# A change to a kernel

A Trainium2 kernel in raw Bass. Each change is traced through the code before it is run; then its result is given, and at the end why.

## The inputs

From the reference program:

~~~python
D_MODEL = 1024
BATCH = 1
SEQ = 512
DEPTH = 2
HEAD_DIM = 128
RET_HEADS = 4
MOBA_HEADS = 4
FOX_HEADS = 8
RET_WIDTH = RET_HEADS * HEAD_DIM
MOBA_WIDTH = MOBA_HEADS * HEAD_DIM
FOX_WIDTH = FOX_HEADS * HEAD_DIM
RET_CHUNK = 128
MOBA_BLOCK = 256
MOBA_TOPK = 3
MOBA_Q_CHUNK = 32
FOX_Q_BLOCK = 128
N_REL_BUCKETS = 32
REL_MAX_DISTANCE = 128
ROPE_BASE = 10000.0
RMS_EPS = 1e-6
GN_EPS = 1e-5
NEG = -1e30
FFN_HIDDEN = ((8 * D_MODEL + 3 * 256 - 1) // (3 * 256)) * 256
N_EVEN = (DEPTH + 1) // 2
N_ODD = DEPTH // 2
EVEN_IN = 4 * RET_WIDTH + 3 * MOBA_WIDTH
ODD_IN = 3 * FOX_WIDTH + FOX_HEADS
kernel_name = "hybrid_retention_moba_fox_block"
_drawn_inputs = setup_inputs
def setup_inputs(seed: int = 0) -> dict:
    key = jax.random.key(seed)
    ks = jax.random.split(key, 15)
    f32 = jnp.float32
    def w(k, shape, fan_in):
        return jax.random.normal(k, shape, f32) * (fan_in ** -0.5)
    def gain(k, shape):
        return 1.0 + 0.05 * jax.random.normal(k, shape, f32)
    return {
        "x": jax.random.normal(ks[0], (BATCH, SEQ, D_MODEL), f32),
        "rel_bias": 0.5 * jax.random.normal(ks[1], (N_REL_BUCKETS, MOBA_HEADS), f32),
        "norm_mix_pre": gain(ks[2], (DEPTH, D_MODEL)),
        "norm_mix_post": gain(ks[3], (DEPTH, D_MODEL)),
        "norm_ffn_pre": gain(ks[4], (DEPTH, D_MODEL)),
        "norm_ffn_post": gain(ks[5], (DEPTH, D_MODEL)),
        "even_w_in": w(ks[6], (N_EVEN, D_MODEL, EVEN_IN), D_MODEL),
        "even_gn": gain(ks[7], (N_EVEN, RET_WIDTH)),
        "even_w_out": w(ks[8], (N_EVEN, RET_WIDTH + MOBA_WIDTH, D_MODEL), RET_WIDTH + MOBA_WIDTH),
        "odd_w_in": w(ks[9], (N_ODD, D_MODEL, ODD_IN), D_MODEL),
        "odd_b_forget": 2.0 + 0.5 * jax.random.normal(ks[10], (N_ODD, FOX_HEADS), f32),
        "odd_w_out": w(ks[11], (N_ODD, FOX_WIDTH, D_MODEL), FOX_WIDTH),
        "ffn_w_in": w(ks[12], (DEPTH, D_MODEL, 2 * FFN_HIDDEN), D_MODEL),
        "ffn_w_out": w(ks[13], (DEPTH, FFN_HIDDEN, D_MODEL), FFN_HIDDEN),
    }
def setup_inputs(seed=0):
    import zlib
    import numpy as np
    out = dict(_drawn_inputs(seed))
    spreads = {}
    factors = {}
    for name, (base, spread) in spreads.items():
        noise = np.random.default_rng([zlib.crc32(name.encode()), seed]).standard_normal(out[name].shape)
        drawn = base * np.exp(spread * noise) if base else spread * noise
        out[name] = __import__('jax').numpy.asarray(drawn.astype(out[name].dtype))
    for name, factor in factors.items():
        out[name] = (out[name] * factor).astype(out[name].dtype)
    return out
~~~

## The kernel

This version passes the check below. Parts that the changes do not touch are left out, as marked.

~~~python
from contextlib import ExitStack
import numpy as np
import concourse.bass as bass
from concourse import mybir
F32 = mybir.dt.float32
F32R = mybir.dt.float32r
BF16 = mybir.dt.bfloat16
ALU = mybir.AluOpType
ACT = mybir.ActivationFunctionType
AX_X = mybir.AxisListType.X
P = 128
SEQ, DIM, HEAD = 512, 1024, 128
TILES = SEQ // P
KT = DIM // P
RET, MOBA, FOX = 4, 4, 8
HIDDEN = 2816
FT = HIDDEN // P
BUCKETS = 32
MOBA_BLOCK, MOBA_TOPK = 256, 3
assert SEQ // MOBA_BLOCK <= MOBA_TOPK
NEG = -1e30
RMS_EPS, GN_EPS = 1e-6, 1e-5
# ... lines 23 to 28 stand in the diff
QK0 = 0
RV0 = QK0 + 2 * (RET + MOBA)
RG0 = RV0 + 4
MV0 = RG0 + 4
OUT0 = MV0 + 4
FIN0 = OUT0 + 8
FOUT0 = FIN0 + 2 * FT
QK1 = FOUT0 + FT
GATE1 = QK1 + 2 * FOX
# ... lines 38 to 43 left out
def build(nc, x_in, weights, norms, gn_gain, rel_bias, forget_bias, ident_in, mask_in, decay_in,
# ... lines 45 to 47 left out
    bias_rows = nc.dram_tensor("bias_rows", [MOBA, P, DIFFS], F32, kind="Internal")
    with ExitStack() as ctx:
# ... lines 50 to 57 left out
        ret_qk = arena("ret_qk", [P, 2 * RET, SEQ], 0)
        moba_qk = arena("moba_qk", [P, 2 * MOBA, SEQ], 16)
        ret_v = arena("ret_v", [P, TILES, RET * HEAD], 32)
        moba_v = arena("moba_v", [P, TILES, MOBA * HEAD], 40)
        ret_gate = arena("ret_gate", [P, TILES, RET * HEAD], 48)
        decay = arena("decay", [P, RET, SEQ], 56)
        rel = arena("rel", [P, MOBA, SEQ], 64)
        gn = arena("gn", [P, RET * HEAD], 72)
# ... lines 66 to 70 left out
        rel_table = arena("rel_table", [P, MOBA], 86)
        fox_qk = arena("fox_qk", [P, 2 * FOX, SEQ], 0)
        fox_v = arena("fox_v", [P, TILES, FOX * HEAD], 32)
        minus_f = arena("minus_f", [P, FOX, SEQ], 48)
        select = arena("select", [P, FOX * P], 64)
        select_r = arena("select_r", [P, FOX * P], 68, F32R)
# ... lines 77 to 81 left out
        x = sb("x", [P, TILES, DIM])
        h_hi = sb("h_hi", [P, KT, SEQ], F32R)
        h_lo = sb("h_lo", [P, KT, SEQ], F32R)
# ... lines 85 to 89 left out
        gain_post = sb("gain_post", [P, DIM])
        gain_pre = sb("gain_pre", [P, DIM])
        ret_y_rows = nc.alloc_sbuf_tensor_at("ret_y_rows", [P, RET, SEQ], F32, offset=gains_at)
        work = sb("work", [P, 4, SEQ])
        squares = sb("squares", [P, DIM], BF16)
        ident = sb("ident", [P, P])
        masks = sb("masks", [P, 2 * P], BF16)
# ... lines 97 to 99 left out
        gn_mean, gn_sum, gn_rstd = (sb(n, [P, 4 * RET]) for n in ("gn_mean", "gn_sum", "gn_rstd"))
        units = TILES * (MOBA + FOX)
        minus_max, row_sum, row_rec = (sb(n, [P, units]) for n in ("minus_max", "row_sum", "row_rec"))
        forget_b = sb("forget_b", [P, 1])
        ps = ctx.enter_context(nc.psum_tensor("ps", [P, 8, SEQ], F32))
        raw_landed = [sem(f"raw_landed{i}") for i in range(RING)]
        hi_done, lo_done, chunk_used = sem("hi_done"), sem("lo_done"), sem("chunk_used")
# ... lines 107 to 117 left out
        moba_v_done, moba_v_read = sem("moba_v_done"), sem("moba_v_read")
        v_done, fox_v_read = sem("v_done"), sem("fox_v_read")
# ... lines 120 to 123 left out
        ret_scored, ret_decayed, ret_out, ret_centred, ret_summed, ret_rstd, ret_normed, ret_y = (
            sem(n) for n in ("ret_scored", "ret_decayed", "ret_out", "ret_centred", "ret_summed",
                             "ret_rstd", "ret_normed", "ret_y"))
        scored, logits, exped, probs, probs_turned, probs_t_ready = (
            sem(n) for n in ("scored", "logits", "exped", "probs", "probs_turned", "probs_t_ready"))
        head_done, head_hi, head_ready = sem("head_done"), sem("head_hi"), sem("head_ready")
# ... lines 130 to 135 left out
        def cols(t, n=1):
            return slice(t * P, (t + n) * P)
        @block.sync
        def _(sp):
# ... lines 140 to 153 left out
            with nc.sync.Fori(1, groups) as g:
                for i in range(RING):
                    sp.wait_ge(chunk_used, g * RING + (i + 1 - RING))
                    sp.dma_start(w_raw[:, i], weights[g * RING + i]).then_inc(raw_landed[i], 16)
            for c in range(groups * RING, N_CHUNKS):
                sp.wait_ge(chunk_used, c + 1 - RING)
                sp.dma_start(w_raw[:, c % RING], weights[c]).then_inc(raw_landed[c % RING], 16)
            for t in range(TILES):
                sp.wait_ge(x_updated, 4 * 3 + t + 1)
                part = slice(0, SEQ if t == TILES - 1 else DIM)
                sp.dma_start(out_tiles[t][:, part], x[:, t, part]).then_inc(stored, 16)
            sp.wait_ge(stored, 16 * (TILES + 1))
        @block.gpsimd
        def _(pool):
# ... lines 168 to 188 left out
            def post_rstds(b, t):
                q = 4 * (b - 1) + t
                if b:
                    pool.wait_ge(post_summed, q + 1)
                    rstd(rstd_post[:, q:q + 1], sum_post[:, q:q + 1], DIM, RMS_EPS, post_rstd)
            def pre_rstds(b, t):
                q = 4 * b + t
                if b < 4:
                    pool.wait_ge(pre_summed, q + 1)
                    rstd(rstd_pre[:, q:q + 1], sum_pre[:, q:q + 1], DIM, RMS_EPS, pre_rstd)
# ... lines 199 to 215 left out
            lows(AHEAD, OUT0 + 3)
# ... lines 217 to 220 left out
            for h in range(RET):
                pool.wait_ge(ret_summed, TILES * (h + 1))
                rstd(gn_rstd[:, 4 * h:4 * h + 4], gn_sum[:, 4 * h:4 * h + 4], HEAD, GN_EPS, ret_rstd)
                y = ret_y_rows[:, h, :].rearrange("p (t d) -> p t d", d=HEAD)
                pool.wait_ge(ret_normed, h + 1)
                nc.gpsimd.tensor_tensor(y, y, ret_gate[:, :, h * HEAD:(h + 1) * HEAD], ALU.mult).then_inc(ret_y, 1)
            at = OUT0 + 3
            for b in range(1, 4):
                if b == 3:
                    lows(at, GATE1)
                    parts = w_hi[:, GATE1 % RING, :].rearrange("p (k m) -> p k m", m=P)
                    raw = w_raw[:, GATE1 % RING, :].rearrange("p (k m) -> p k m", m=P)
                    pool.wait_ge(hi_done, GATE1 + 1)
                    nc.gpsimd.tensor_tensor(parts[:, :, 32:32 + FOX], raw[:, :, 0:FOX],
                                            parts[:, :, 0:FOX].bitcast(F32), ALU.subtract).then_inc(lo_done, 1)
# ... lines 236 to 248 left out
        def _(act):
# ... lines 250 to 254 left out
            def high(c, group=0):
                act.wait_ge(raw_landed[c % RING], group * 16 + 16 * (c // RING + 1))
                nc.scalar.activation(w_hi[:, c % RING], w_raw[:, c % RING], ACT.Copy).then_inc(hi_done, 1)
            def highs(c0, c1):
                n = (c1 - c0) // RING
                if n > 1:
                    with nc.scalar.Fori(0, n) as g:
                        for i in range(RING):
                            high(c0 + i, g)
                    c0 += n * RING
                for c in range(c0, c1):
                    high(c)
            def sum_post_squares(b, t):
# ... lines 268 to 270 left out
                else:
                    act.wait_ge(chunk_used, AFTER[b])
# ... lines 273 to 279 left out
            def sum_pre_squares(b, t):
# ... lines 281 to 287 left out
                elif t:
# ... lines 289 to 291 left out
            def turned_high(b, t):
                act.wait_ge(h_turned, 4 * b + t + 1)
                nc.scalar.activation(h_hi[:, :, cols(t)],
                                     ps[:, 2 * t:2 * t + 2, :].rearrange("p a (k s) -> p (a k) s", s=P),
                                     ACT.Copy).then_inc(h_hi_done, 1)
            def boundary(b):
# ... lines 298 to 305 left out
                if b == 0:
                    high(0)
# ... lines 308 to 310 left out
                if b == 0:
                    high(1)
                    high(2)
                sums(2, False, True)
                if b == 0:
                    high(3)
# ... lines 317 to 322 left out
                    act.dma_start(gain_pre[:], norms[b + 1, 0].partition_broadcast(P)).then_inc(gain_pre_landed, 16)
                if 0 < b < 4:
                    act.wait_ge(x_updated, 4 * b)
                    act.dma_start(gain_post[:], norms[b, 1].partition_broadcast(P)).then_inc(gain_post_landed, 16)
# ... lines 327 to 333 stand in the diff
                        u, i = unit0 + n, QUERY_ORDER[n % TILES]
                        act.wait_ge(logits, u + 1)
                        nc.scalar.activation(work[:, n % 4, 0:(i + 1) * P], work[:, n % 4, 0:(i + 1) * P],
                                             ACT.Exp, bias=minus_max[:, u:u + 1], scale=-1.0,
                                             accum_out=row_sum[:, u:u + 1]).then_inc(exped, 1)
                    m = n - 3
                    if 0 <= m < n_units:
# ... lines 341 to 347 stand in the diff
                                             ps[:, 4 + 2 * (u % 2), 0:(i + 1) * P].rearrange("p (j q) -> p j q", q=P),
# ... lines 349 to 355 stand in the diff
                def pair(p, gate_bank, group=0, step=0):
                    at = group * step
                    c = c0 + 2 * p
                    high(c + AHEAD + 2, group)
                    high(c + AHEAD + 3, group)
                    act.wait_ge(chunk_used, group * RING + (c + 2))
                    if tile0 + p >= 2:
                        act.wait_ge(product_done, at + (tile0 + p - 1))
                    nc.scalar.activation(work[:, p % 2, :], ps[:, gate_bank, :], ACT.Silu).then_inc(silu_done, 1)
                    act.wait_ge(product_done, at + (tile0 + p + 1))
                    nc.scalar.activation(prod_hi[:, at + p, :] if step else prod_hi[:, p, :],
                                         work[:, 2 + p % 2, :], ACT.Copy).then_inc(product_hi, 1)
                high(c0 + AHEAD)
                high(c0 + AHEAD + 1)
# ... lines 370 to 374 left out
            act.dma_start(ident[:], ident_in).then_inc(ident_landed, 16)
# ... lines 376 to 379 left out
            act.dma_start(masks[:], mask_in).then_inc(tables_landed, 16)
            act.dma_start(forget_b[0:FOX, :], forget_bias).then_inc(tables_landed, 16)
            highs(QK0 + AHEAD, QK0 + 12)
            act.wait_ge(rel_copied, 1)
            act.dma_start(bias_rows.ap(), bias_row[0:MOBA, :].unsqueeze(1).to_broadcast([MOBA, P, DIFFS])).then_inc(rel_stored, 16)
            highs(QK0 + 12, RV0 + 4)
            act.wait_ge(rel_stored, 16)
            act.dma_start(rel[:], bass.AP(bias_rows, P - 1, [[DIFFS - 1, P], [P * DIFFS, MOBA], [1, SEQ]])).then_inc(rel_landed, 16)
            highs(RV0 + 4, OUT0 + 3)
# ... lines 389 to 394 stand in the diff
                    n = TILES * h + t
                    if n:
                        act.wait_ge(ret_summed, n)
                    nc.scalar.activation(squares[:, 0:P], ret_y_rows[:, h, cols(t)], ACT.Square,
                                         accum_out=gn_sum[:, n:n + 1]).then_inc(ret_summed, 1)
            def copy_moba_v(t):
                if t < TILES - 1:
# ... lines 402 to 424 stand in the diff
            highs(FOUT0 + AHEAD + 2, QK1 + AHEAD)
            boundary(2)
            act.dma_start(select[0:FOX, :], select_in).then_inc(select_landed, 16)
            highs(QK1 + AHEAD, GATE1 + 7)
            act.wait_ge(forget_logit, 1)
            own(nc.scalar.activation(gate_work[0:FOX, 3, :], gate_work[0:FOX, 2, :], ACT.Exp))
            nc.scalar.activation(gate_work[0:FOX, 2, :], gate_work[0:FOX, 3, :], ACT.Ln, bias=1.0).then_inc(forget_log, 1)
            highs(GATE1 + 7, OUT1 + 6)
            def copy_v(*tiles):
                for t in tiles:
                    if t < TILES - 1:
                        act.wait_ge(v_done, t + 1)
# ... lines 437 to 443 stand in the diff
            highs(FOUT1 + AHEAD + 2, N_CHUNKS)
            def last_mean_square(half):
                act.wait_ge(chunk_used, N_CHUNKS if half else FOUT1 + FT // 2)
                if half:
# ... lines 448 to 450 left out
                nc.scalar.activation(squares[:, 0:SEQ], ps[:, 6 + half, :], ACT.Square, scale=DIM ** -0.5,
# ... lines 452 to 457 left out
            act.dma_start(out_tiles[TILES - 1][:, SEQ:DIM], x[:, TILES - 1, SEQ:DIM]).then_inc(stored, 16)
        @block.vector
        def _(vec):
# ... lines 461 to 465 left out
            def post(b, t):
                q = 4 * (b - 1) + t
                row = work[:, 2 * (t % 2):2 * (t % 2) + 2, :].rearrange("p a s -> p (a s)")
# ... lines 469 to 478 left out
            def pre(b, t):
                q = 4 * b + t
                row = work[:, 2 * (t % 2):2 * (t % 2) + 2, :].rearrange("p a s -> p (a s)")
# ... lines 482 to 485 left out
                elif t >= 2:
# ... lines 487 to 490 left out
            def turned_low(b, t):
                vec.wait_ge(h_hi_done, 4 * b + t + 1)
                nc.vector.tensor_tensor(
                    h_lo[:, :, cols(t)], ps[:, 2 * t:2 * t + 2, :].rearrange("p a (k s) -> p (a k) s", s=P),
                    h_hi[:, :, cols(t)].bitcast(F32), ALU.subtract).then_inc(h_ready, 1)
            def boundary(b):
# ... lines 497 to 511 left out
                if b == 0:
                    vec.wait_ge(rel_rows_done, 2)
                    nc.vector.tensor_copy(bias_row[0:MOBA, :].rearrange("h (a s) -> h a s", a=2),
                                          ps[0:MOBA, 6:8, 0:DIFFS // 2]).then_inc(rel_copied, 1)
# ... lines 516 to 523 left out
            def evacuate(to, bank, scale=None):
                if scale is None:
                    ins = nc.vector.tensor_copy(to, ps[:, bank, :])
                else:
                    ins = nc.vector.tensor_scalar(to, ps[:, bank, :], scale, None, ALU.mult)
                ins.then_inc(evacuated, 1)
            def head_low(hd):
# ... lines 531 to 537 stand in the diff
                        u, h, i = unit0 + n, n // TILES, QUERY_ORDER[n % TILES]
                        vec.wait_ge(scored, u + 1)
# ... lines 540 to 546 stand in the diff
                    if 0 <= m < n_units:
                        u, i = unit0 + m, QUERY_ORDER[m % TILES]
                        vec.wait_ge(exped, u + 1)
                        own(nc.vector.reciprocal(row_rec[:, u:u + 1], row_sum[:, u:u + 1]))
                        nc.vector.tensor_scalar(work[:, m % 4, 0:(i + 1) * P], work[:, m % 4, 0:(i + 1) * P],
# ... lines 552 to 558 stand in the diff
                def pair(p, up_bank, group=0, step=0):
                    at = group * step
                    vec.wait_ge(silu_done, at + (tile0 + p + 1))
                    if tile0 + p >= 2:
                        vec.wait_ge(product_ready, at + (tile0 + p - 1))
                    nc.vector.tensor_tensor(work[:, 2 + p % 2, :], work[:, p % 2, :], ps[:, up_bank, :],
# ... lines 565 to 567 left out
                    nc.vector.tensor_tensor(prod_lo[:, tile, :], work[:, 2 + p % 2, :],
# ... lines 569 to 576 left out
            for i in range(2 * RET):
                vec.wait_ge(chunk_used, QK0 + i + 1)
                to, bank = ret_qk[:, i, :], ps[:, i % 4, :]
                nc.vector.tensor_tensor(to, bank, rotary[:, 0, :], ALU.mult).then_inc(turned_parts, 1)
# ... lines 581 to 588 left out
            for i in range(2 * MOBA):
                vec.wait_ge(chunk_used, QK0 + 2 * RET + i + 1)
                evacuate(moba_qk[:, i, :], i % 4, SCALE if i < MOBA else None)
            vec.wait_ge(chunk_used, RG0)
# ... lines 593 to 596 left out
            def decays(h):
                for j in range(TILES):
# ... lines 599 to 601 left out
                    nc.vector.tensor_tensor(probs_t[:, h % 2, j, 0:SEQ - j * P], ps[:, j, 0:SEQ - j * P],
                                            decay[:, h, 0:SEQ - j * P], ALU.mult).then_inc(ret_decayed, 1)
            def by_tile(row):
                return row.rearrange("p (t d) -> p t d", d=HEAD)
            def centre(h):
                bank, mean = by_tile(ps[:, 4 + 2 * (h % 2), :]), gn_mean[:, 4 * h:4 * h + 4]
                vec.wait_ge(ret_out, h + 1)
                own(nc.vector.tensor_reduce(mean, bank, AX_X, ALU.add))
                own(nc.vector.tensor_scalar(mean, mean, 1.0 / HEAD, None, ALU.mult))
                nc.vector.tensor_tensor(by_tile(ret_y_rows[:, h, :]), bank, mean.unsqueeze(2).to_broadcast([P, TILES, HEAD]),
                                        ALU.subtract).then_inc(ret_centred, 1)
            def norm(h):
                y = by_tile(ret_y_rows[:, h, :])
                vec.wait_ge(ret_rstd, h + 1)
                vec.wait_ge(ret_centred, h + 1)
                nc.vector.tensor_tensor(
                    y, y, gn_rstd[:, 4 * h:4 * h + 4].unsqueeze(2).to_broadcast([P, TILES, HEAD]),
                    ALU.mult).then_inc(ret_normed, 1)
            for h in range(RET):
                decays(h)
                if h:
# ... lines 623 to 631 stand in the diff
            first = 2 * (RET + MOBA) + TILES
            for scale, g0 in ((SCALE, 0), (None, FOX // 4)):
                with nc.vector.Fori(g0, g0 + FOX // 4) as g:
                    for i in range(4):
                        vec.wait_ge(chunk_used, g * 4 + (QK1 + i + 1))
                        evacuate(fox_qk[:, g * 4 + i, :], i, scale)
            vec.wait_ge(select_landed, 16)
            nc.vector.tensor_copy(select_r[0:FOX, :], select[0:FOX, :]).then_inc(select_ready, 1)
            z, low, neg, one, total = (gate_work[0:FOX, n, :] for n in range(5))
            vec.wait_ge(chunk_used, GATE1 + 1)
            own(nc.vector.tensor_scalar(z, ps[0:FOX, 4, :], forget_b[0:FOX, :], None, ALU.add))
            own(nc.vector.tensor_copy(low, ps[32:32 + FOX, 4, :]))
# ... lines 644 to 651 left out
            own(nc.vector.tensor_copy(f_hi[0:FOX, :], total))
            nc.vector.tensor_tensor(f_lo[0:FOX, :], total, f_hi[0:FOX, :].bitcast(F32), ALU.subtract).then_inc(f_ready, 1)
            vec.wait_ge(chunk_used, V1 + 4)
            for t in range(TILES):
                evacuate(fox_v[:, t, 0:SEQ], t)
# ... lines 657 to 663 stand in the diff
            for t in range(TILES - 1):
                post(4, t)
            vec.wait_ge(x_updated, 14)
            for half in range(2):
                at = slice(half * SEQ, (half + 1) * SEQ)
                vec.wait_ge(last_summed, half + 1)
                own(nc.vector.tensor_tensor(work[:, 2 + half, :], ps[:, 6 + half, :], gain_post[:, at], ALU.mult))
            vec.wait_ge(post_rstd, 16)
            for half in range(2):
                at = slice(half * SEQ, (half + 1) * SEQ)
                nc.vector.scalar_tensor_tensor(
                    out=x[:, TILES - 1, at], in0=work[:, 2 + half, :], scalar=rstd_post[:, 15:16],
                    in1=x[:, TILES - 1, at], op0=ALU.mult, op1=ALU.add).then_inc(x_updated, 1)
        @block.tensor
        def _(pe):
            mm = nc.tensor.matmul
            def exact(to, held, moved, start, stop):
                mm(to, held[0], moved[0], start=start, stop=False)
                mm(to, held[0], moved[1], start=False, stop=False)
                return mm(to, held[1], moved[0], start=False, stop=stop)
            def column_chunk(c, bank, at=slice(0, SEQ)):
                for k in range(KT):
                    last = exact(ps[:, bank, at], [w[:, c % RING, cols(k)] for w in (w_hi, w_lo)],
                                 [h[:, k, at] for h in (h_hi, h_lo)], k == 0, k == KT - 1)
                return last
            def row_chunk(c, k0, n_k, banks, tiles=range(TILES), source=(h_hi, h_lo), done=None):
                for kk in range(2):
                    k = k0 + kk
                    for t in tiles:
                        last = exact(ps[:, banks[t], :], [s[:, k, cols(t)] for s in source],
                                     [w[:, c % RING, kk * SEQ:(kk + 1) * SEQ] for w in (w_hi, w_lo)],
                                     k == 0, k == n_k - 1)
                        if done is not None and k == n_k - 1 and t < TILES - 1:
                            last.then_inc(done, 1)
                return last
            def turn(b, t):
# ... lines 700 to 702 left out
                for k in range(KT):
                    last = nc.tensor.transpose(ps[:, 2 * t + k // 4, cols(k % 4)],
                                               work[:, 2 * (t % 2) + k // 4, cols(k % 4)], ident[:])
                last.then_inc(h_turned, 1)
            def first_columns(b):
# ... lines 708 to 716 left out
                for i in range(AHEAD):
                    column_chunk(c0 + i, i, slice(SEQ // 2, SEQ)).then_inc(chunk_used, 1)
            def rows(c0, n, n_k, banks, source=(h_hi, h_lo), ready=None, k0=0):
                for i in range(n):
# ... lines 721 to 723 left out
                    row_chunk(c0 + i, k0 + 2 * i, n_k, banks, source=source).then_inc(chunk_used, 1)
            def last_rows(b, k0, n_k, banks, source=(h_hi, h_lo)):
                c0 = AFTER[b] - 4
                for t in range(TILES):
                    for i in range(4):
# ... lines 729 to 732 left out
                        last = row_chunk(c0 + i, k0 + 2 * i, n_k, banks, (t,), source)
                        if t == TILES - 1:
                            last.then_inc(chunk_used, 1)
                        elif i == 3:
                            last.then_inc(y_done, 1)
            halves = [[2 * t + half for t in range(TILES)] for half in range(2)]
            def filler(heads, unit0, c0):
                def tile(t):
                    if t == 0:
                        pe.wait_ge(logits, unit0 + TILES * heads)
                        pe.wait_ge(lo_done, c0 + 1)
                    row_chunk(c0, 0, KT, halves[0], (t,))
                last = TILES * heads
                return {last + 1: lambda: tile(0), last + 2: lambda: tile(1)}
            def project_out(b, c0, head0):
                def ready(k):
                    pe.wait_ge(head_ready, head0 + k + 1)
                row_chunk(c0, 0, KT, halves[0], (2, 3)).then_inc(chunk_used, 1)
                rows(c0 + 1, 3, KT, halves[0], ready=ready, k0=2)
                last_rows(b, 0, KT, halves[1])
            def ffn(b, c_in, c_out, tile0):
                first_columns(b)
                with nc.tensor.Fori(0, (2 * FT - AHEAD) // RING) as g:
                    for i in range(RING):
# ... lines 757 to 759 left out
                        column_chunk((c_in + AHEAD + i) % RING, 2 * (i % 4) + 1).then_inc(chunk_used, 1)
                def ready(k):
                    pe.wait_ge(product_ready, tile0 + k + 1)
                source = (prod_hi, prod_lo)
# ... lines 764 to 784 stand in the diff
                        continue
                    m = n - 3
                    if 0 <= m < n_units:
                        u, i = unit0 + m, QUERY_ORDER[m % TILES]
                        pe.wait_ge(probs, u + 1)
                        if u >= 2:
                            pe.wait_ge(probs_t_ready, u - 1)
                            if masked and m < 2:
                                pe.wait_ge(fox_v_read, m + 1)
                        else:
                            pe.wait_ge(ret_centred, RET - 1 + u)
                        for j in range(i + 1):
                            last = nc.tensor.transpose(ps[:, 4 + 2 * (u % 2), cols(j)],
                                                       work[:, m % 4, cols(j)], ident[:])
# ... lines 799 to 805 stand in the diff
                        if hd == KT:
                            pe.wait_ge(fox_v_read, TILES)
                        for j in range(TILES):
                            last = mm(ps[:, 5 + 2 * (hd % 2), j * P:SEQ], v[:, j, h * HEAD:(h + 1) * HEAD],
                                      probs_t[:, h % 2, j, j * P:SEQ], start=j == 0, stop=j == TILES - 1)
                        last.then_inc(head_done, 1)
                    if n in also:
                        also[n]()
            pe.wait_ge(ident_landed, 16)
            def warm(n):
                for _ in range(n):
                    mm(ps[:, 7, 0:P], ident[:], ident[:], start=True, stop=True)
# ... lines 818 to 822 left out
            for half in range(2):
                mm(ps[0:MOBA, 6 + half, 0:DIFFS // 2], rel_table[0:BUCKETS + 1, :],
# ... lines 825 to 827 left out
            for c in range(QK0 + AHEAD, RV0):
                pe.wait_ge(evacuated, c - QK0 - 3)
                pe.wait_ge(lo_done, c + 1)
                column_chunk(c, (c - QK0) % 4).then_inc(chunk_used, 1)
            rows(RV0, 4, KT, [4, 5, 6, 7])
            pe.wait_ge(evacuated, RV0)
            rows(RG0, 4, KT, [0, 1, 2, 3])
            pe.wait_ge(evacuated, RV0 + TILES)
            def moba_values(t):
                if t >= 2:
                    pe.wait_ge(moba_v_read, t - 1)
                for i in range(4):
# ... lines 840 to 849 stand in the diff
                        pe.wait_ge(ret_decayed, 4 * (h - 1) + j + 1)
                    else:
                        pe.wait_ge(gate_done, j + 1)
                    mm(ps[:, j, 0:SEQ - j * P], ret_qk[:, RET + h, cols(j)], ret_qk[:, h, j * P:SEQ],
                       start=True, stop=True).then_inc(ret_scored, 1)
            def ret_output(h):
                pe.wait_ge(ret_decayed, 4 * h + 4)
                if h >= 2:
                    pe.wait_ge(ret_centred, h - 1)
                for i in range(TILES):
                    for j in range(i + 1):
                        last = mm(ps[:, 4 + 2 * (h % 2), cols(i)], probs_t[:, h % 2, j, cols(i - j)],
                                  ret_v[:, j, h * HEAD:(h + 1) * HEAD], start=j == 0, stop=j == i)
# ... lines 863 to 874 stand in the diff
            ret_scores(1)
            ret_output(0)
            ret_scores(2)
            ret_output(1)
            moba_values(1)
            ret_scores(3)
            ret_output(2)
# ... lines 882 to 890 stand in the diff
            first = 2 * (RET + MOBA) + TILES
            first_columns(2)
            for c in range(QK1 + AHEAD, GATE1):
                pe.wait_ge(evacuated, first + c - QK1 - 3)
                pe.wait_ge(lo_done, c + 1)
                column_chunk(c, (c - QK1) % 4).then_inc(chunk_used, 1)
            pe.wait_ge(lo_done, GATE1 + 1)
            for k in range(KT):
                mm(ps[:, 4, :], w_hi[:, GATE1 % RING, cols(k)], h_hi[:, k, :], start=k == 0, stop=False)
                last = mm(ps[:, 4, :], w_hi[:, GATE1 % RING, cols(k)], h_lo[:, k, :], start=False, stop=k == KT - 1)
            last.then_inc(chunk_used, 1)
            pe.wait_ge(evacuated, first + 2 * FOX)
            rows(V1, 4, KT, [0, 1, 2, 3])
            pe.wait_ge(f_ready, 1)
            pe.wait_ge(select_ready, 1)
            def spread(h):
                pe.wait_ge(evacuated, first + 2 * FOX + h + 1)
                mm(ps[:, h % TILES, :], select_r[0:FOX, cols(h)], f_hi[0:FOX, :], start=True, stop=False)
# ... lines 909 to 915 stand in the diff
                for h in ((0, 1), (2, 3), (4, 5, 6, 7))[i]:
                    spread(h)
            fox(0)
            pe.wait_ge(lo_done, V1 + 8)
            row_chunk(V1 + 7, 6, KT, [4, 5, 6, 7], done=v_done).then_inc(chunk_used, 1)
            fox(1)
            project_out(3, OUT1, KT)
            ffn(3, FIN1, FOUT1, FT)
def constants():
    f32 = np.float32
    ident = np.eye(P, dtype=f32)
    mask = np.where(np.arange(P)[None, :] > np.arange(P)[:, None], NEG, 0.0)
    gap = np.arange(SEQ)[None, :] - np.arange(P)[:, None]
    log_g = np.log1p(-(2.0 ** (-5.0 - np.arange(RET))))
    decay = np.where(gap[:, None, :] >= 0, np.exp(log_g[None, :, None] * np.maximum(gap, 0)[:, None, :]), 0.0)
    inv = np.power(f32(10000.0), -np.arange(0, HEAD, 2, dtype=f32) / f32(HEAD)).astype(f32)
    angle = (np.arange(SEQ, dtype=f32)[None, :] * inv[:, None]).astype(f32).astype(np.float64)
    cos, sin = np.cos(angle), np.sin(angle)
    rotary = np.stack([np.concatenate([cos, cos]), np.concatenate([sin, -sin])], axis=1)
    rel = SEQ - 1 - np.arange(DIFFS)
    n = np.maximum(rel, 0)
    exact = BUCKETS // 2
    large = exact + (np.log(np.maximum(n, 1).astype(f32) / exact) / np.log(128 / exact)
                     * (BUCKETS - exact)).astype(np.int32)
    bucket = np.where(n < exact, n, np.minimum(large, BUCKETS - 1))
    onehot = np.zeros((BUCKETS + 1, DIFFS), f32)
    onehot[bucket, np.arange(DIFFS)] = rel >= 0
    onehot[BUCKETS] = np.where(rel < 0, NEG, 0.0)
    select = -np.repeat(np.eye(FOX, dtype=f32), P, axis=1)
    return ident, mask, (decay * SCALE).astype(f32), rotary.astype(f32), onehot, select
def column_chunks(w):
    n = w.shape[1] // P
    return w.reshape(KT, P, n, P).transpose(2, 1, 0, 3).reshape(n, P, KT * P)
# ... lines 949 to 954 stand in the diff
def kernel(x, rel_bias, norm_mix_pre, norm_mix_post, norm_ffn_pre, norm_ffn_post, even_w_in, even_gn,
           even_w_out, odd_w_in, odd_b_forget, odd_w_out, ffn_w_in, ffn_w_out):
    import concourse.bacc as bacc
    from concourse.bass_utils import run_bass_kernel_spmd
    import ml_dtypes
    a = np.asarray
    even, odd = a(even_w_in)[0], a(odd_w_in)[0]
    ffn_in, ffn_out = a(ffn_w_in), a(ffn_w_out)
    rw, mw, fw = RET * HEAD, MOBA * HEAD, FOX * HEAD
    q_and_k = np.concatenate([even[:, :2 * rw], even[:, 4 * rw:4 * rw + 2 * mw]], axis=1)
# ... lines 965 to 971 stand in the diff
        *ffn_chunks(ffn_in[1], ffn_out[1]),
    ])
    assert stream.shape == (N_CHUNKS, P, CHUNK)
    pre = [a(norm_mix_pre)[0], a(norm_ffn_pre)[0], a(norm_mix_pre)[1], a(norm_ffn_pre)[1]]
    post = [a(norm_mix_post)[0], a(norm_ffn_post)[0], a(norm_mix_post)[1], a(norm_ffn_post)[1]]
    ident, mask, decay, rotary, onehot, select = constants()
    arrays = {
        "x_in": a(x)[0],
        "weights": stream,
        "norms": np.stack([np.stack(pre), np.stack(post)], axis=1),
        "gn_gain": a(even_gn)[0],
        "rel_bias": np.concatenate([a(rel_bias), np.ones((1, MOBA), np.float32)]),
        "forget_bias": a(odd_b_forget)[0][:, None],
        "ident_in": ident,
        "mask_in": np.concatenate([ident, mask], axis=1).astype(ml_dtypes.bfloat16),
# ... lines 987 to 992 left out
    arrays = {n: np.ascontiguousarray(v) for n, v in arrays.items()}
    args = {n: nc.dram_tensor(n, v.shape, mybir.dt.from_np(v.dtype), kind="ExternalInput").ap()
            for n, v in arrays.items()}
    out = nc.dram_tensor("out", (SEQ, DIM), F32, kind="ExternalOutput").ap()
    build(nc, **args, out=out)
    result = run_bass_kernel_spmd(nc, [arrays], core_ids=[0])
    return result.results[0]["out"].reshape(1, SEQ, DIM)
~~~

## The check

Each version is built for the chip and then run in the instruction-level simulator with its race detector on. The run must end, and the outputs must be finite and agree with the reference within bounds. A version can fail by a data race, a semaphore race, a deadlock, NaN or inf, wrong values, a read of memory that it has not written, or a refusal by the build. The simulator fills memory that was never written with NaN and refuses most reads of bytes that still belong to an earlier tile. The race detector takes semaphore waits and drains, with what follows from them, as order. Queue order serves between TensorE's matmuls and transposes, except in the row-tile case below; on another engine it does not order a compute instruction's write after an earlier compute instruction's read, whatever the distance. It also counts as data races, when nothing orders them, two engines on one PSUM bank and 32-partition quadrant, reads included; two matmuls from different row tiles of one tiling mode into one bank and quadrant; and two Pool instructions in which different Q7 cores both read or both write the same 16 partitions, the cores being counted from each operand's start partition. A wait on an engine's compute instruction covers its earlier compute instructions. Most reads of SBUF or PSUM bytes last written under another tensor's name are refused, padding included.

## Change 1, to the kernel above

~~~diff
--- before.py
+++ after.py
@@ -23,6 +23,10 @@
 SCALE = HEAD ** -0.5
 DIFFS = SEQ + P
 QUERY_ORDER = (3, 0, 2, 1)
+RET_PLACE = (0, 1, 3, 5)
+MOBA_PLACE = (2, 4, 6, 7)
+FOX_PLACE = tuple(range(KT, KT + FOX))
+MOBA_BANKS, FOX_BANKS = (1, 2, 3), (0, 1, 2, 3)
 RING = 8
 AHEAD = 4
 CHUNK = 1024
@@ -327,7 +331,7 @@
             def head_high(hd):
                 act.wait_ge(head_done, hd + 1)
                 nc.scalar.activation(h_hi[:, hd % KT, :], ps[:, 5 + 2 * (hd % 2), :], ACT.Copy).then_inc(head_hi, 1)
-            def attention(heads, unit0, head0, also={}):
+            def attention(heads, unit0, places, also={}):
                 n_units = TILES * heads
                 for n in range(n_units + 7):
                     if n < n_units:
@@ -341,7 +345,7 @@
                         h, i, u = m // TILES, QUERY_ORDER[m % TILES], unit0 + m
                         act.wait_ge(probs_turned, u + 1)
                         if h >= 2:
-                            act.wait_ge(head_done, head0 + h - 1)
+                            act.wait_ge(head_done, places[h - 2] + 1)
                         elif unit0 == 0:
                             act.wait_ge(ret_out, RET - 1 + h)
                         nc.scalar.activation(probs_t[:, h % 2, 0:i + 1, cols(i)],
@@ -349,7 +353,7 @@
                                              ACT.Copy).then_inc(probs_t_ready, 1)
                     m = n - 6
                     if m >= 0 and m % TILES == 3:
-                        head_high(head0 + m // TILES)
+                        head_high(places[m // TILES])
                     if n in also:
                         also[n]()
             def ffn(c0, tile0):
@@ -389,6 +393,7 @@
             act.wait_ge(chunk_used, MV0)
             for t in range(TILES):
                 nc.scalar.activation(ret_gate[:, t, :], ps[:, t, :], ACT.Silu).then_inc(gate_done, 1)
+            high(OUT0 + 3)
             def squares_of(h):
                 act.wait_ge(ret_centred, h + 1)
                 for t in range(TILES):
@@ -402,23 +407,21 @@
                     act.wait_ge(moba_v_done, t + 1)
                 else:
                     act.wait_ge(chunk_used, OUT0)
-                nc.scalar.activation(moba_v[:, t, :], ps[:, 5 + 2 * (t % 2), :], ACT.Copy).then_inc(moba_v_read, 1)
+                bank = 0 if t == TILES - 1 else 5 + 2 * (t % 2)
+                nc.scalar.activation(moba_v[:, t, :], ps[:, bank, :], ACT.Copy).then_inc(moba_v_read, 1)
             copy_moba_v(0)
             squares_of(0)
             squares_of(1)
             copy_moba_v(1)
             squares_of(2)
-            def last_squares():
-                squares_of(3)
-                copy_moba_v(3)
             def load_gains():
-                act.wait_ge(head_done, RET)
+                act.wait_ge(head_done, RET_PLACE[-1] + 1)
                 act.dma_start(gain_post[:], norms[0, 1].partition_broadcast(P)).then_inc(gain_post_landed, 16)
                 act.dma_start(gain_pre[:], norms[1, 0].partition_broadcast(P)).then_inc(gain_pre_landed, 16)
-            attention(MOBA, 0, RET, {
-                1: lambda: copy_moba_v(2), 2: last_squares, 4: lambda: head_high(0),
-                5: lambda: head_high(1), 7: lambda: head_high(2), 8: lambda: head_high(3),
-                9: lambda: high(OUT0 + 3), 14: load_gains})
+            attention(MOBA, 0, MOBA_PLACE, {
+                1: lambda: copy_moba_v(2), 2: lambda: squares_of(3), 4: lambda: head_high(RET_PLACE[0]),
+                5: lambda: head_high(RET_PLACE[1]), 6: lambda: copy_moba_v(3),
+                11: lambda: head_high(RET_PLACE[2]), 15: lambda: head_high(RET_PLACE[3]), 17: load_gains})
             highs(OUT0 + 4, FIN0 + AHEAD)
             boundary(1)
             ffn(FIN0, 0)
@@ -437,7 +440,7 @@
                     else:
                         act.wait_ge(chunk_used, OUT1)
                     nc.scalar.activation(fox_v[:, t, SEQ:2 * SEQ], ps[:, 4 + t, :], ACT.Copy).then_inc(fox_v_read, 1)
-            attention(FOX, TILES * MOBA, KT, {2: lambda: copy_v(0, 2), 3: lambda: copy_v(1, 3)})
+            attention(FOX, TILES * MOBA, FOX_PLACE, {2: lambda: copy_v(0, 2), 3: lambda: copy_v(1, 3)})
             highs(OUT1 + 6, FIN1 + AHEAD)
             boundary(3)
             ffn(FIN1, FT)
@@ -531,7 +534,7 @@
                 vec.wait_ge(head_hi, hd + 1)
                 nc.vector.tensor_tensor(h_lo[:, hd % KT, :], ps[:, 5 + 2 * (hd % 2), :],
                                         h_hi[:, hd % KT, :].bitcast(F32), ALU.subtract).then_inc(head_ready, 1)
-            def attention(heads, unit0, head0, table, also={}):
+            def attention(heads, unit0, places, banks, table, also={}):
                 n_units = TILES * heads
                 for n in range(n_units + 8):
                     if n < n_units:
@@ -540,7 +543,7 @@
                         if n >= 4:
                             vec.wait_ge(probs_turned, u - 3)
                         nc.vector.tensor_tensor_reduce(
-                            work[:, n % 4, 0:(i + 1) * P], ps[:, u % 4, 0:(i + 1) * P], table(h, i),
+                            work[:, n % 4, 0:(i + 1) * P], ps[:, banks[n % len(banks)], 0:(i + 1) * P], table(h, i),
                             -1.0, float(np.finfo(np.float32).max), ALU.add, ALU.min,
                             minus_max[:, u:u + 1]).then_inc(logits, 1)
                     m = n - 1
@@ -552,7 +555,7 @@
                                                 row_rec[:, u:u + 1], None, ALU.mult).then_inc(probs, 1)
                     m = n - 7
                     if m >= 0 and m % TILES == 3:
-                        head_low(head0 + m // TILES)
+                        head_low(places[m // TILES])
                     if n in also:
                         also[n]()
             def ffn(c0, tile0):
@@ -623,9 +626,10 @@
                     centre(h - 1)
                 if h >= 2:
                     norm(h - 2)
-            attention(MOBA, 0, RET, lambda h, i: rel[:, h, (TILES - 1 - i) * P:SEQ],
-                      {0: lambda: norm(2), 1: lambda: centre(3), 3: lambda: norm(3), 5: lambda: head_low(0),
-                       6: lambda: head_low(1), 8: lambda: head_low(2), 9: lambda: head_low(3)})
+            attention(MOBA, 0, MOBA_PLACE, MOBA_BANKS, lambda h, i: rel[:, h, (TILES - 1 - i) * P:SEQ],
+                      {0: lambda: norm(2), 1: lambda: centre(3), 3: lambda: norm(3),
+                       5: lambda: head_low(RET_PLACE[0]), 6: lambda: head_low(RET_PLACE[1]),
+                       12: lambda: head_low(RET_PLACE[2]), 16: lambda: head_low(RET_PLACE[3])})
             boundary(1)
             ffn(FIN0, 0)
             boundary(2)
@@ -657,7 +661,7 @@
             for h in range(FOX):
                 vec.wait_ge(f_spread, h + 1)
                 evacuate(minus_f[:, h, :], h % TILES)
-            attention(FOX, TILES * MOBA, KT, lambda h, i: minus_f[:, h, 0:(i + 1) * P])
+            attention(FOX, TILES * MOBA, FOX_PLACE, FOX_BANKS, lambda h, i: minus_f[:, h, 0:(i + 1) * P])
             boundary(3)
             ffn(FIN1, FT)
             vec.wait_ge(product_ready, 2 * FT)
@@ -764,21 +768,22 @@
                 rows(c_out, FT // 2, FT, halves[0], source, ready)
                 rows(c_out + FT // 2, FT // 2 - 4, FT, halves[1], source)
                 last_rows(b + 1, FT - 8, FT, halves[1], source)
-            def attention(heads, unit0, head0, q, k, v, masked, also={}, part=None):
+            def attention(heads, unit0, places, banks, q, k, v, masked, also={}, part=None):
                 n_units = TILES * heads
                 for n in range(n_units + 6 if part != 0 else TILES):
                     if n < n_units and (n >= TILES or part != 1):
                         u, h, i = unit0 + n, n // TILES, QUERY_ORDER[n % TILES]
-                        if n >= 4:
-                            pe.wait_ge(logits, u - 3)
+                        bank = banks[n % len(banks)]
+                        if n >= len(banks):
+                            pe.wait_ge(logits, u + 1 - len(banks))
                         elif masked:
                             pe.wait_ge(evacuated, first + 2 * FOX + TILES + TILES + n + 1)
                         else:
-                            pe.wait_ge(ret_decayed, 4 * (RET - 1) + n + 1)
-                        last = mm(ps[:, u % 4, 0:(i + 1) * P], q[:, h, cols(i)], k[:, h, 0:(i + 1) * P],
+                            pe.wait_ge(ret_decayed, 4 * (RET - 1) + bank + 1)
+                        last = mm(ps[:, bank, 0:(i + 1) * P], q[:, h, cols(i)], k[:, h, 0:(i + 1) * P],
                                   start=True, stop=True)
                         if masked:
-                            last = mm(ps[:, u % 4, cols(i)], masks[:, 0:P], masks[:, P:2 * P],
+                            last = mm(ps[:, bank, cols(i)], masks[:, 0:P], masks[:, P:2 * P],
                                       start=False, stop=True, skip_group_check=True)
                         last.then_inc(scored, 1)
                     if part == 0:
@@ -799,7 +804,7 @@
                         last.then_inc(probs_turned, 1)
                     m = n - 5
                     if m >= 0 and m % TILES == 3:
-                        h, hd = m // TILES, head0 + m // TILES
+                        h, hd = m // TILES, places[m // TILES]
                         pe.wait_ge(probs_t_ready, unit0 + m + 1)
                         if hd >= 2:
                             pe.wait_ge(head_ready, hd - 1)
@@ -840,10 +845,10 @@
                     if t == 0:
                         pe.wait_ge(lo_done, MV0 + i + 1)
                     last = row_chunk(MV0 + i, 2 * i, KT, [5 + 2 * (t % 2)] * TILES, (t,))
-                    if t == TILES - 1:
-                        last.then_inc(chunk_used, 1)
-                    elif i == 3:
+                    if i == 3:
                         last.then_inc(moba_v_done, 1)
+            def last_moba_values(i):
+                row_chunk(MV0 + i, 2 * i, KT, [0] * TILES, (TILES - 1,)).then_inc(chunk_used, 1)
             def ret_scores(h):
                 for j in range(TILES):
                     if h >= 1:
@@ -863,12 +868,13 @@
                 last.then_inc(ret_out, 1)
             def ret_turn(h):
                 pe.wait_ge(ret_y, h + 1)
-                if h >= 2:
-                    pe.wait_ge(head_ready, h - 1)
+                place = RET_PLACE[h]
+                if place >= 2:
+                    pe.wait_ge(head_ready, place - 1)
                 else:
-                    pe.wait_ge(moba_v_read, h + 3)
+                    pe.wait_ge(moba_v_read, 3)
                 for t in range(TILES):
-                    last = nc.tensor.transpose(ps[:, 5 + 2 * (h % 2), cols(t)], ret_y_rows[:, h, cols(t)], ident[:])
+                    last = nc.tensor.transpose(ps[:, 5 + 2 * (place % 2), cols(t)], ret_y_rows[:, h, cols(t)], ident[:])
                 last.then_inc(head_done, 1)
             moba_values(0)
             ret_scores(0)
@@ -882,9 +888,13 @@
             def last_output():
                 moba_values(2)
                 ret_output(3)
-            attention(MOBA, 0, RET, moba_qk[:, 0:MOBA], moba_qk[:, MOBA:2 * MOBA], moba_v, False,
-                      {1: last_output, 2: lambda: moba_values(3), 3: lambda: ret_turn(0),
-                       4: lambda: ret_turn(1), 6: lambda: ret_turn(2), 7: lambda: ret_turn(3),
+            def fill_values(*parts):
+                for i in parts:
+                    last_moba_values(i)
+            attention(MOBA, 0, MOBA_PLACE, MOBA_BANKS, moba_qk[:, 0:MOBA], moba_qk[:, MOBA:2 * MOBA], moba_v, False,
+                      {1: last_output, 2: lambda: fill_values(0, 1), 3: lambda: ret_turn(0),
+                       4: lambda: ret_turn(1), 5: lambda: fill_values(2), 6: lambda: fill_values(3),
+                       10: lambda: ret_turn(2), 14: lambda: ret_turn(3),
                        **filler(MOBA, 0, OUT0)})
             project_out(1, OUT0, 0)
             ffn(1, FIN0, FOUT0, 0)
@@ -909,7 +919,7 @@
                 mm(ps[:, h % TILES, :], select_r[0:FOX, cols(h)], f_lo[0:FOX, :],
                    start=False, stop=True).then_inc(f_spread, 1)
             def fox(part):
-                attention(FOX, TILES * MOBA, KT, fox_qk[:, 0:FOX], fox_qk[:, FOX:2 * FOX], fox_v, True,
+                attention(FOX, TILES * MOBA, FOX_PLACE, FOX_BANKS, fox_qk[:, 0:FOX], fox_qk[:, FOX:2 * FOX], fox_v, True,
                           filler(FOX, TILES * MOBA, OUT1), part)
             for i in range(3):
                 rows(V1 + 4 + i, 1, KT, [4, 5, 6, 7], k0=2 * i)
@@ -949,6 +959,9 @@
 def row_chunks(w):
     k, n = w.shape[0] // (2 * P), w.shape[1] // SEQ
     return w.reshape(k, 2, P, n, SEQ).transpose(3, 0, 2, 1, 4).reshape(n * k, P, 2 * SEQ)
+def mixed_rows(w):
+    order = np.argsort(RET_PLACE + MOBA_PLACE)
+    return w.reshape(RET + MOBA, HEAD, DIM)[order].reshape(DIM, DIM)
 def ffn_chunks(w_in, w_out):
     both = np.stack([column_chunks(w_in[:, :HIDDEN]), column_chunks(w_in[:, HIDDEN:])], axis=1)
     return [both.reshape(2 * FT, P, CHUNK), row_chunks(w_out)]
@@ -965,7 +978,7 @@
     gate = np.concatenate([odd[:, 3 * fw:], np.zeros((DIM, P - FOX), np.float32)], axis=1)
     stream = np.concatenate([
         column_chunks(q_and_k), row_chunks(even[:, 2 * rw:3 * rw]), row_chunks(even[:, 3 * rw:4 * rw]),
-        row_chunks(even[:, 4 * rw + 2 * mw:]), row_chunks(a(even_w_out)[0]),
+        row_chunks(even[:, 4 * rw + 2 * mw:]), row_chunks(mixed_rows(a(even_w_out)[0])),
         *ffn_chunks(ffn_in[0], ffn_out[0]),
         column_chunks(odd[:, :2 * fw]), column_chunks(gate), row_chunks(odd[:, 2 * fw:3 * fw]),
         row_chunks(a(odd_w_out)[0]),
~~~

### Trace

1. The diff, hunk by hunk.
 - Constants: `RET_PLACE`, `MOBA_PLACE`, `FOX_PLACE`, `MOBA_BANKS`, `FOX_BANKS`.
 - ACT attention: `places` replaces `head0` in the `head_done` wait and in `head_high`.
 - ACT: `high(OUT0 + 3)` moves before the retention squares.
 - ACT: `copy_moba_v(3)` reads bank 0 and moves from n=2 to n=6; the copies of retention heads 2 and 3 and `load_gains` move.
 - DVE: logits read `banks[n % len(banks)]`; `head_low` slots follow places.
 - PE: score banks, their `logits`/`ret_decayed` waits, and `hd` change.
 - PE: value tile 3 becomes `last_moba_values(i)` in bank 0, spread over n=2, 5, 6.
 - PE: `ret_turn` uses `place`, and waits `moba_v_read` 3 for both places 0 and 1.
 - FOX calls take the new arguments.
 - Host: `mixed_rows` permutes the rows of `even_w_out`.

2. Host order. `np.argsort` of (0,1,3,5,2,4,6,7) gives (0,1,4,2,5,3,6,7). Place 2 therefore takes source head 4 (MOBA 0), place 3 takes RET 2, place 4 takes MOBA 1, place 5 takes RET 3. This matches the places, so the projection is right.

3. Does the increment order of the head semaphores match the places? PE `head_done`: `ret_turn(0)` at n=3 gives 1, `ret_turn(1)` at 4 gives 2, MOBA 0 at 8 gives 3, `ret_turn(2)` at 10 gives 4, MOBA 1 at 12 gives 5, `ret_turn(3)` at 14 gives 6, and MOBA 2 and 3 at 16 and 20 give 7 and 8. ACT `head_high` runs places 0,1,2,3,4,5,6,7 at n=4,5,9,11,13,15,17,21. DVE `head_low` runs them at n=5,6,10,12,14,16,18,22. All three orders agree. Banks 5 and 7 are reused after `head_ready` place-1, which is the previous user of the same parity. `load_gains` waits `head_done` 6, the last turn's read of `ret_y_rows`.

4. Score banks. n=0 uses bank 1 and waits `ret_decayed` 12+1+1=14, n=1 uses bank 2 with 15, n=2 uses bank 3 with 16. n=3 returns to bank 1 and waits `logits` 1; n=15 uses bank 1 and waits 13. DVE uses the same index. FOX has four banks with unit0=16, so `n % 4` equals the old `u % 4`, and `u + 1 - 4` is the old `u - 3`. FOX places give head 8+h, as before.

5. Bank 0. The last retention scores there are read by the decay that gives `ret_decayed` 13; PE has waited for 14 at n=0. Value tile 3 begins with `k == 0` at n=2 and ends with i=3 at n=6. Other matmuls in between write other banks, and the Trainium skill's PSUM page gives the start flag the scope of its own bank, so the partial sum survives. ACT reads it after `chunk_used` 28, reached at n=6. Filler tile 0 rewrites bank 0 at n=17; by then PE has waited `probs_t_ready` 8 at n=12, an ACT instruction of n=10, later than the n=6 copy. That reuse is ordered.

6. Does a retention head overwrite `h_hi` while the delayed value matmuls still need it? Parts 0 and 1 read k=0..3 at n=2, and `head_high(0)` waits `head_done` 1 from n=3. Places 0 and 1 touch k=0 and 1 only. Parts 2 and 3 read k=4..7 at n=5 and 6; place 2 comes after PE n=8. Ordered, for the low half as well, since DVE follows `head_hi`.

7. `high(OUT0 + 3)` is chunk 31, slot 7. Its raw load waits `chunk_used` 24, which ACT has just awaited as `MV0`. Chunk 23, the earlier holder of slot 7, is used by then. Pool takes the low part later and needs only `hi_done`. The chunk counts stay 4 for MV0 to MV0+3.

8. Who orders the new ACT write of `moba_v` tile 3 before its reads? The write is `moba_v[:, t, :]` with t=3, at ACT n=6 under `6: lambda: copy_moba_v(3)`, incrementing `moba_v_read` to 4. The old `pe.wait_ge(moba_v_read, h + 3)` waited 4 for h=1. The new line waits 3 for both. No printed PE line now waits for 4.

9. The first read is head 0's product at PE n=8, m=3, hd=2: `for j in range(TILES)` reads `v[:, j, h * HEAD:(h + 1) * HEAD]`, hence `moba_v[:, 3, 0:128]`. Its waits are `probs_t_ready` 4 and `head_ready` 1; the `hd == KT` wait does not apply.
 - `probs_t_ready` 4 is the probability copy of unit 3, made at ACT n=6 (m=n-3=3). In the ACT loop that copy precedes `if n in also`. The value copy comes just after the instruction waited for, so the wait does not cover it.
 - `head_ready` 1 is `head_low(0)`, which rests on `head_hi` 1 from ACT n=4. It is earlier too.

10. Could another wait already passed by PE cover it transitively? At PE n=8 the score waits `logits` 6, that is DVE n=5, whose work precedes any knowledge of ACT n=6. The transpose of u=5 waits `probs` 6 and `probs_t_ready` 4. `probs` 6 is DVE n=6 on `exped` 6, the exponential of unit 5 at ACT n=5. DVE n=6 also has waited `scored` 7 and `probs_turned` 3, which are PE events. The earlier `ret_turn` waits rest on `ret_y` 1 and 2, from Pool, which follow early ACT squares. `chunk_used` 28 orders PE before ACT, the wrong direction. Nothing reaches past ACT's unit-3 probability copy.

11. Did the old code get this elsewhere as well? There, hd=4 waited `head_ready` 3, through `head_high(2)` at ACT n=7, and `copy_moba_v(3)` stood at n=2. Both covers went with the move. The next product, n=12, waits `probs_t_ready` 8 and is covered, so the fault is confined to head 0, tile 3.

12. Progress check up to there: ACT n=6 needs PE's part 3 at n=6, which needs `probs` 4 and `probs_t_ready` 2 from ACT n=4. PE n=3 needs `moba_v_read` 3 from ACT n=1 and `ret_y` 1. `squares_of(3)` needs `ret_centred` 4 from DVE n=1, after PE's `last_output` at n=1. No cycle.

13. Ranking. The unordered ACT write and PE read of `moba_v[:, 3, 0:128]` is missing order on every schedule. Depending on the speed of ACT, the read might also find bytes not yet written under that name, which would surface as a refused read; since the two accesses lie close together and the absence of order is certain, a data race is the more likely report. The bank moves, places and weight order otherwise close.

Verdict before the run: it fails with a data race (chance of passing: 5 in 100).

### Result

The version failed with a data race.

~~~text
RaceCondition: Single-core race (core 0)
READ(moba_v_52) without proper synchronization with prior op WRITE(moba_v_52) which is Activation instruction #85, but this READ is only synchronized with Activation instructions through #84.
Prior Instruction I-775 : ACT Activation wait:S[chunk_used]>=28 out=[dt.float32@moba_v_52_set+1536:[[2048, 128], [1, 512]]] in=[dt.float32@ps_set:[[4096, 128], [1, 512]], 0, 1, 0] func=ActivationFunctionType.Copy  update:S[moba_v_read]++1
Current Instruction I-3524 :  PE Matmult out=[dt.float32@ps_set+2944:[[4096, 128], [1, 128]]] in=[dt.float32@probs_t_57_set+1920:[[4096, 128], [1, 128]], dt.float32@moba_v_52_set+1536:[[2048, 128], [1, 128]]] start_tensor_calc=False stop_tensor_calc=True tile_size=(128, 128) tile_position=(0, 0)  update:S[head_done]++1
~~~

## Trying a fix

Steps 8 and 9 found this: offset 1536 is 3 * 512, tile 3 of `moba_v`; ACT #85 is `copy_moba_v(3)`, #84 the unit-3 probability copy. The matmul at 2944 is the last of head 0 in bank 5. It needs `moba_v_read` 4.

~~~diff
--- before.py
+++ after.py
@@ -809,4 +809,6 @@
                         if hd >= 2:
                             pe.wait_ge(head_ready, hd - 1)
+                        if hd == MOBA_PLACE[0]:
+                            pe.wait_ge(moba_v_read, TILES)
                         if hd == KT:
                             pe.wait_ge(fox_v_read, TILES)
~~~

Place 2 occurs only for MOBA head 0, since FOX places start at 8. The fourth `moba_v_read` increment comes from the copy itself, and later heads follow in PE's stream. The copy at ACT n=6 needs `chunk_used` 28 from PE n=6, before the new wait at n=8, so no cycle arises. Delayed banks, turns and chunk counts recount as ordered; a hidden fault in left-out lines is the remaining risk. Chance of passing: 92 in 100.

The patched version passed the check.

The check's pass confirms that `moba_v_read` 4 orders the value copy before head 0's product; the patched version was not run on a chip. The patch cures the fault and keeps the whole change. The wait precedes all four matmuls, although only the one at j=3 reads tile 3. The same wait could stand in a slot 7 of the tensor engine's MOBA dictionary; that form was not run.

## Why change 1 failed

By the check's rule, a wait on an engine's compute instruction covers its earlier compute instructions, not the one after it, so a read by another engine needs a wait that reaches the write itself. Before the change `ret_turn(1)` gave that order with `pe.wait_ge(moba_v_read, h + 3)`. The product's own wait for `probs_t_ready` 4 gave it too, because the value copy then stood at n=2, before the unit-3 probability copy at n=6; so the lowered count alone would not have left the read unordered.

On a chip, the Trainium skill's overview says engines run in parallel and synchronize only through semaphores, so stale values could enter the product; how often is not run.

The trace in hindsight. Steps 8 to 10 decided it, and they hold: the dropped wait, a copy that stands just behind the instruction waited for, and no transitive cover.

Step 13's doubt over a refused read is settled: the run reported a race. The patched version's pass supports the closings on banks, places and weight order in the simulator. Step 7's account of Pool's low part and step 10's account of Pool's order lean partly on left-out lines.

To carry over. When a copy moves to a later trip of a software-pipelined loop, or a consumer's count is lowered, check that some wait of the first reader covers the copy itself, not merely the instruction issued just before it.
